# A change to a kernel

A Trainium2 kernel in raw Bass. Each change is traced through the code before it is run; then its result is given, and at the end why.

## The inputs

From the reference program:

~~~python
D_MODEL = 1024
BATCH = 1
SEQ = 256
DEPTH = 1
CHUNK = 64
HEAD_DIM = 64
N_HEADS_SB = 4
N_HEADS_CH = 8
CONV_CH = 256
CONV_WIDTH = 3
N_PREV_CHUNKS = 8
BAND = (N_PREV_CHUNKS + 1) * CHUNK
REL_CLIP = 128
Q_BLOCK = 128
D_SB = N_HEADS_SB * HEAD_DIM
D_CH = N_HEADS_CH * HEAD_DIM
D_MIX = D_SB + D_CH + CONV_CH
D_IN = 3 * D_SB + 3 * D_CH + 3 * CONV_CH
N_OUT_GROUPS = D_MIX // HEAD_DIM
D_FF = ((8 * D_MODEL // 3 + 255) // 256) * 256
EPS = 1e-6
GMLP_WIDTH = 768
GMLP_GROUPS = 4
GMLP_GROUP_DIM = GMLP_WIDTH // GMLP_GROUPS
GMLP_CHUNK = 128
HEADS_PER_GROUP = 4
DILATED_GROUPS = ((128, 1), (512, 4), (2048, 16))
N_ATTN_GROUPS = 3
N_ATTN_HEADS = N_ATTN_GROUPS * HEADS_PER_GROUP
ATTN_WIDTH = N_ATTN_HEADS * HEAD_DIM
ATTN_OUT_WIDTH = HEADS_PER_GROUP * HEAD_DIM
ATTN_BLOCK = 128
ROPE_THETA = 500000.0
ROT_DIM = HEAD_DIM // 4
N_BRANCHES = 2
IN_WIDTH = 2 * GMLP_WIDTH + 3 * ATTN_WIDTH + N_BRANCHES * D_MODEL
D_FF_2 = 2816
_drawn_inputs = setup_inputs
def setup_inputs(seed=0):
    out = dict(first_inputs(seed))
    for name, value in second_inputs(seed + 1).items():
        if name != "x":
            out[name + "_2"] = value
    return out
def setup_inputs(seed=0):
    import zlib
    import numpy as np
    out = dict(_drawn_inputs(seed))
    spreads = {}
    factors = {'q_norm_w': 4.219,
     'k_norm_w': 5.337,
     'out_norm_w': 3.388,
     'ffn_norm_w': 4.665,
     'mix_norm_g_2': 7.198,
     'gmlp_norm_g_2': 27.676,
     'ffn_norm_g_2': 16.537,
     'conv_b_2': 47.222,
     'final_norm_g_2': 8.111,
     'b_spatial_2': 3.419}
    for name, (base, spread) in spreads.items():
        noise = np.random.default_rng([zlib.crc32(name.encode()), seed]).standard_normal(out[name].shape)
        drawn = base * np.exp(spread * noise) if base else spread * noise
        out[name] = __import__('jax').numpy.asarray(drawn.astype(out[name].dtype))
    for name, factor in factors.items():
        out[name] = (out[name] * factor).astype(out[name].dtype)
    return out
~~~

## The kernel

This version passes the check below. Parts that the changes do not touch are left out, as marked.

~~~python
import concourse.bass as bass
from concourse import mybir
import numpy as np
F32 = mybir.dt.float32
F32R = mybir.dt.float32r
I32 = mybir.dt.int32
ALU = mybir.AluOpType
ACT = mybir.ActivationFunctionType
AX = mybir.AxisListType
D = 1024
FF = 2816
NF = FF // 128
KT = D // 128
EPS = 1e-6
BIG = 1.0e30
HOLD = 4
WARM = 9
LAST = 640
UNIT = 1024
# ... lines 20 to 27 stand in the diff
MAGIC = 1.5 * 2.0 ** 23
TWO_PI = 6.283185307179586
TP_HI = round(TWO_PI * 1024) / 1024
TP_LO = TWO_PI - TP_HI
PI_32 = 3.1415925
INV_FREQ = [1.0, 0.1939227432012558, 0.03760603070259094, 0.007292664609849453, 0.0014142135623842478,
            0.00027424818836152554, 5.3182957344688475e-05, 1.0313385246263351e-05]
TURNS = {8: -1.6105975943630455, 16: 2.3772461169130457, 24: -0.8939688666801969}
def split_angle(v):
    hi = round(TURNS[v] * 1024) / 1024
    return hi, TURNS[v] - hi
def ffn_steps():
    steps = [("up", 0)]
    for f in range(NF):
        steps.append(("gu" if f >= 4 else "g", f))
        if 0 <= f - 3 < NF - HOLD:
            steps.append(("dn", f - 3))
    return steps + [("dn", f) for f in range(NF - HOLD, NF)]
def merge_steps():
    steps = [("gate", d) for d in range(GATES_AHEAD)]
    for d in range(KT):
        if d + GATES_AHEAD < KT:
            steps.append(("gate", d + GATES_AHEAD))
        steps.append(("br", d))
        if 0 <= d - HOLD:
            steps.append(("out", d - HOLD))
    return steps + [("out", d) for d in range(KT - HOLD, KT)]
def weight_units():
    units = []
    def tiles(name, c0):
        units.append([(name, k, c0, 128) for k in range(KT)])
    def groups(name, cols):
        for c0, w in cols:
            per = UNIT // w
            for k in range(0, KT, per):
                units.append([(name, k + i, c0, w) for i in range(per)])
    def ffn(gate, up, up0, down):
        for what, f in ffn_steps():
            if what == "up":
                groups(up, [(up0, 512)])
            elif what == "dn":
                units.append([(down, f, 0, D)])
            else:
                tiles(gate, f * 128)
                if what == "gu":
                    tiles(up, up0 + f * 128)
    groups("w_in", GROUPS_1)
    for c0 in CONV_COLS:
        tiles("w_in", c0)
# ... lines 77 to 79 left out
    groups("w_in_2", GROUPS_2)
    for c in range(6):
        tiles("w_in_2", c * 128)
    for what, d in merge_steps():
        if what == "gate":
            for b in range(2):
                tiles("w_in_2", GATE_COLS + b * D + d * 128)
        elif what == "br":
# ... lines 88 to 96 left out
    def done(self, *name):
        self.count += 1
        self.also(*name)
        return self.sem, 1
    def also(self, *name):
        assert not name or self.value.setdefault(name, self.count) == self.count, name
    def of(self, *name):
        return self.sem, self.value[name] if self.counted else 0
    def now(self):
        return self.sem, self.count
class Waits:
    def __init__(self, engine):
        self.engine, self.had = engine, {}
    def wait_ge(self, sem, value):
        if self.had.get(sem.name, 0) < value:
            self.had[sem.name] = value
            self.engine.wait_ge(sem, value)
class Count:
    def then_inc(self, sem, value):
        return self
    def wait_ge(self, sem, value):
        return self
    def step(self, *operands, **options):
        return self
    matmul = transpose = activation = preload_act_table_set = tensor_tensor = tensor_scalar = step
    scalar_tensor_tensor = tensor_copy = tensor_reduce = tensor_tensor_reduce = reciprocal = step
    memset = affine_select = iota = dma_start = step
def flat(ap):
    return ap.rearrange("p a b -> p (a b)")
def by64(ap):
    return ap.rearrange("p (g d) -> p g d", d=64)
def over64(ap):
    return ap.unsqueeze(2).broadcast_to([128, ap.shape[1], 64])
def half_cols(hf):
    return slice(hf * 512, hf * 512 + 512)
GROUP_1 = [0, 4, 6, 10, 14]
# ... lines 133 to 139 stand in the diff
NU = 226
NR, NH, LA = 4, 7, 5
DL = [(p, t) for p in range(2) for t in (1, 0)]
def numbered(steps, u, sizes):
    plan = []
    for what, n in steps:
        plan.append((what, n, u))
        u += sizes[what]
    return plan
def ffn_plan(base):
    return numbered(ffn_steps(), base, {"up": 4, "gu": 2, "g": 1, "dn": 1})[1:]
def merge_plan():
    return numbered(merge_steps(), MERGE, {"gate": 2, "br": 1, "out": 1})
def gate_bank(f):
    return (f + 2) % 4 if f < 4 else (2 * f + 2) % 4
def two_block_program(nc, T, out):
    def at(off, name, shape, dt=F32):
        return nc.alloc_sbuf_tensor_at(name, shape, dt, offset=off)
    class Arena:
        def __init__(self, lo, hi=229360):
            self.lo, self.hi = lo, hi
        def __call__(self, name, shape, dt=F32):
            off, n = self.lo, 4
            for s in shape[1:]:
                n *= s
            grain = 512 if n >= 512 else 32
            off = (off + grain - 1) // grain * grain
# ... lines 167 to 187 left out
    xb_h, xb_l = xb[:, :, 0, :], xb[:, :, 1, :]
    first = at(xb_at, "first", [128, KT, XT + 512])
# ... lines 190 to 220 left out
    tri, negs = [at(wk_at + 512 * i, n, [128, 128]) for i, n in enumerate(("tri", "negs"))]
# ... lines 222 to 224 left out
    dgr_h, dgr_l = [at(N.lo + 1024 * i, f"dgr{p}", [128, 256], F32R) for i, p in enumerate("hl")]
# ... lines 226 to 229 left out
    sb_hl, cv_hl = [[at(o + 2048 * j, f"sq{p}{o}", [128, 512], F32R) for j, p in enumerate("hl")]
# ... lines 231 to 259 left out
    qtok = at(xa_at, "qtok", [128, 2, 768])
    ktok = at(xa_at + 6144, "ktok", [128, 2, 768])
# ... lines 262 to 274 left out
    vtok = N2("vtok", [128, 2, 768])
    zv = N2("zv", [128, 2, 768])
    rtmp = N2("rtmp", [128, 4, 96])
    uT = N2("uT", [128, 6, 256])
# ... lines 279 to 283 left out
    pb = [nc.alloc_psum_tensor(f"bank{i}", [128, 512], F32) for i in range(8)]
# ... lines 285 to 288 left out
    s_first = [semaphore(f"first{k}") for k in range(KT)]
# ... lines 290 to 299 left out
    def sync(e):
# ... lines 301 to 305 left out
        def load_to(c0, c1):
            for c in range(c0, c1 + 1):
# ... lines 308 to 310 left out
        for k in range(KT):
            e.dma_start(first[:, k, :], T["first"][k]).then_inc(s_first[k], 16)
# ... lines 313 to 346 left out
    def tensor(e):
# ... lines 348 to 356 left out
        def token_unit(u, width, k0, ts, xh, xl, banks, parity=False):
            h, l = whi[u % NH], wlo[u % NH]
            for t in ts:
                rows = slice(t, 256, 2) if parity else slice(t * 128, t * 128 + 128)
                for i in range(UNIT // width):
                    k, c = k0 + i, slice(i * width, (i + 1) * width)
                    m = mm3(pb[banks[t]][:, 0:width], xh[:, k, rows], xl[:, k, rows], h[:, c], l[:, c],
                            k == 0, k == KT - 1)
            return m
# ... lines 366 to 392 left out
        def group_1(i, n):
            width = GROUPS_1[i][1]
            banks = (2 * (i % 2), 2 * (i % 2) + 1)
            u = GROUP_1[i] + n
            w.wait_ge(*dve.of("lo", u))
            for t in range(2):
                if i >= 2 and n == 0:
                    w.wait_ge(*act.of("group", i - 2, t))
                m = token_unit(u, width, n * (UNIT // width), (t,), xa_h, xa_l, banks)
# ... lines 402 to 491 left out
        def conv_unit(n):
            u, bank = CONV + n, n % 2
            w.wait_ge(*dve.of("lo", u))
            w.wait_ge(*(act.of("group", 4, bank) if n < 2 else dve.of("conv", n - 2)))
# ... lines 496 to 572 left out
        def held_out(s, units, left, freed):
            for i, u in enumerate(units):
# ... lines 575 to 581 left out
            for i, u in enumerate(units):
# ... lines 583 to 593 left out
        def mix_1(k):
            return xb_h[:, k, :], xb_l[:, k, :], dve.of("y", k)
# ... lines 596 to 616 left out
        def ffn(n, x, base, s_in, s_out, up_freed):
            g = gated[n]
            xh, xl = x[:, :, 0, :], x[:, :, 1, :]
            for t in range(2):
                for i in range(4):
# ... lines 622 to 628 left out
                    m = token_unit(u, 512, 2 * i, (t,), xh, xl, (0, 1))
# ... lines 630 to 633 left out
            for what, f, u in ffn_plan(base):
                bank = gate_bank(f)
                if what == "dn" and f < NF - HOLD:
# ... lines 637 to 644 left out
                elif what != "dn":
# ... lines 646 to 656 left out
                        for i in range(2):
                            w.wait_ge(*act.of("ux", n, 1))
                            for j in range(2):
                                for t in range(2):
                                    c = j * 256 + t * 128
                                    m = tr(pb[i][:, c:c + 128], g.ux[t][:, (2 * i + j) * 128:(2 * i + j) * 128 + 128])
                            m.then_inc(*pe.done("upT", n, i))
                if what == "gu":
                    w.wait_ge(*dve.of("lo", u + 1))
                    w.wait_ge(*(dve.of("gate", n, 2 * (f - 4) + 1) if f < 6 else dve.of("up", n, f - 2)))
                    feature_unit(u + 1, bank + 1, x).then_inc(*pe.done("free", u + 1))
        def down(n):
            g = gated[n]
            return lambda i: (g.hh[(NF - HOLD + i) % 6], g.hl[(NF - HOLD + i) % 6], dve.of("hl", n, NF - HOLD + i))
        ffn(1, xa, FFN_1, 1, 2, lambda t: dve.of("conv", 5) if t else act.of("cv ln"))
        held_out(2, range(FFN_1 + 62, FFN_1 + 66), down(1),
                 lambda hf: dve.of("up", 1, NF - 2) if hf else dve.of("gate", 1, NF - 2))
        def group_2(i, n, ts=(0, 1)):
            width = GROUPS_2[i][1]
            banks = (2 * i % 3, (2 * i + 1) % 3)
            u, k0 = GROUP_2[i] + n, n * (UNIT // width)
            w.wait_ge(*dve.of("lo", u))
            for t in ts:
                if n == 0 and i > 0:
                    j = 2 * i + t - 3
                    w.wait_ge(*(act.of("group 2", j // 2, j % 2) if j >= 0 else dve.of("T", 2, 1, 0)))
                elif n == 0:
# ... lines 684 to 690 stand in the diff
            w.wait_ge(*freed)
            for j in range(2):
                for t in range(2):
                    c = (2 * i + j) * 128
                    m = tr(pb[bank][:, j * 256 + t * 128:j * 256 + t * 128 + 128], src[:, t, c:c + 128])
            m.then_inc(*pe.done(what, i))
        def dl_scores(m):
            p, t = DL[m]
            if m == 0:
                w.wait_ge(*dve.of("kT", 2))
                w.wait_ge(*act.of("qT", 2))
            for g in range(3):
                c = slice((0, 256, 384)[g], (256, 384, 512)[g])
                keys = slice(0, 256) if g == 0 else slice(t * 128, t * 128 + 128)
                for i in range(2):
                    r = slice(64 * i, 64 * i + 64)
                    if g == 0 and m > 0:
                        w.wait_ge(*dve.of("dl score", m - 1, i))
                    x = mm(pb[4 + 2 * i][:, c], qt[r, 2 * g + p, t * 128:t * 128 + 128], kt[r, 2 * g + p, keys], True, True)
                    if g == 2:
                        x.then_inc(*pe.done("dl score", m, i))
        def dl_probs(m):
            for i in range(2):
                bank = 5 + 2 * i
                w.wait_ge(*dve.of("dl prob", m, i))
                if m > 0:
                    w.wait_ge(*(dve.of("dl pT", m - 1, 1) if i else act.of("dl pT", m - 1, 0)))
                for b in range(4):
                    c = slice(b * 128, b * 128 + 128)
                    x = tr(pb[bank][:, c], sc[i][:, c])
                x.then_inc(*pe.done("dl T", m, i))
        def dl_out(m):
            p, t = DL[m]
            for b, (g, k) in enumerate(((0, 0), (0, 1), (1, t), (2, t))):
                for i in range(2):
                    w.wait_ge(*(dve.of("dl pT", m, 1) if i else act.of("dl pT", m, 0)))
                    c = (4 * g + 2 * p + i) * 64
                    x = mm(pb[3][64 * i:64 * i + 64, p * 256 + t * 128:p * 256 + t * 128 + 128], vtok[:, k, c:c + 64],
                           pt[i][:, b * 128:b * 128 + 128], b == 0, b == 3)
            x.then_inc(*pe.done("dl out", m))
        def token_mix(i):
            bank = 4 + i
            w.wait_ge(*(act.of("dl pT", 3, 0) if i == 1 else dve.of("dl score", 3, i // 2)))
            for c in (2 * i, 2 * i + 1):
                for t in range(2):
                    o = (c % 2) * 256 + t * 128
                    ga, gb = c * 128 // 192, (c * 128 + 64) // 192
                    if ga == gb:
                        m = mm(pb[bank][:, o:o + 128], zv[:, t, c * 128:c * 128 + 128], ws[:, ga, :], True, True)
                    else:
                        mm(pb[bank][0:64, o:o + 128], zv[:, t, c * 128:c * 128 + 64], ws[:, ga, :], True, True)
                        m = mm(pb[bank][64:128, o:o + 128], zv[:, t, c * 128 + 64:c * 128 + 128], ws[:, gb, :], True, True)
            m.then_inc(*pe.done("mixed", i))
        def u_unit(c, freed):
            u, bank = U_2 + c, (1, 0, 2, 0, 1, 2)[c]
            w.wait_ge(*dve.of("lo", u))
            w.wait_ge(*freed)
            feature_unit(u, bank, xb).then_inc(*pe.done("free", u))
        for n in range(4):
            if n == 3:
                norm_transposes(2, 1, lambda hf: dve.of("T", 2, 0, hf))
# ... lines 752 to 796 stand in the diff
        w.wait_ge(*pool.of("ws"))
        w.wait_ge(*dve.of("v norm", 1))
        for i in range(3):
            token_mix(i)
        u_unit(4, dve.of("u", 0))
        u_unit(5, dve.of("u", 2))
        for what, d, u in merge_plan():
            if what == "gate":
                for b in range(2):
                    w.wait_ge(*dve.of("lo", u + b))
                    if d == 0:
                        w.wait_ge(*dve.of("u", 4 if b else 3))
                    else:
                        w.wait_ge(*dve.of("gate sum", d - 1, b))
                    feature_unit(u + b, b, xb).then_inc(*pe.done("free", u + b))
            elif what == "br":
                h, l = whi[u % NH], wlo[u % NH]
                w.wait_ge(*dve.of("lo", u))
                w.wait_ge(*dve.of("token lo", 2))
                for k in range(KT):
                    b = k // 6
                    if k in (0, 6):
                        if d > 0:
                            w.wait_ge(*dve.of("branch", d - 1, b))
                        else:
                            w.wait_ge(*(dve.of("dl lo") if b else dve.of("u", 5)))
                    mm(pb[2 + b][:, :], h[:, k * 128:k * 128 + 128], flat(xa[:, k, :, :]), k in (0, 6), False)
                for k in range(KT):
                    m = mm(pb[2 + k // 6][:, 0:256], l[:, k * 128:k * 128 + 128], xa[:, k, 0, :], False, k in (5, 7))
                m.then_inc(*pe.done("free", u))
            elif d < KT - HOLD:
                w.wait_ge(*dve.of("lo", u))
                w.wait_ge(*dve.of("m lo", d))
                for t in range(2):
                    for hf in range(2):
                        if d == 0:
# ... lines 833 to 848 left out
        for n, (bank, c0, c1) in enumerate(((6, 0, 512), (7, 512, 768), (0, 768, 1024))):
            for i in range(HOLD):
# ... lines 851 to 854 left out
                m = mm3(pb[bank][:, 0:c1 - c0], lh[:, 128:256], ll[:, 128:256], whi[u % NH][:, c0:c1], wlo[u % NH][:, c0:c1],
                        n == 2 and i == 0, i == HOLD - 1)
            m.then_inc(*pe.done("end", n))
    def scalar(e):
        w = Waits(e)
        ready = {"unit": 4}
        def op(o, i, f, **options):
            return e.activation(o, i, f, **options)
        def copy(o, i, **options):
            return e.activation(o, i, ACT.Copy, **options)
        def hi_to(n):
            for u in range(ready["unit"], min(n, NU - 1) + 1):
                w.wait_ge(*landed(u))
                if u >= NH:
                    w.wait_ge(*pe.of("free", u - NH))
                copy(whi[u % NH][:, :], raw_of(u)).then_inc(*act.done("hi", u))
                ready["unit"] = u + 1
        e.preload_act_table_set("natural_log_exp_and_others")
        for k in range(KT):
            u, i = k // 2, k % 2
            w.wait_ge(s_first[k], 16)
            copy(xa_h[:, k, :], first[:, k, 0:256], scale=first[:, k, 256:257]).then_inc(*act.done("xhi", k))
            copy(whi[u][:, half_cols(i)], first[:, k, XT:XT + 512]).then_inc(*act.done("hi", u, i))
        hi_to(4)
        for i in range(2):
            op(xsq[:, 4 * i:4 * i + 4, :], first[:, 4 * i:4 * i + 4, 0:256], ACT.Square).then_inc(*act.done("square", i))
        hi_to(6)
        def group_1(i, dst):
            width = GROUPS_1[i][1]
            if i:
                w.wait_ge(*pool.of("rstd", 0))
            w.wait_ge(*pe.of("free", GROUP_1[i] + width // 128 - 1))
            for t in range(2):
                scaled = {"scale": rstd[:, t:t + 1]} if i else {}
                copy(dst[:, t, 0:width], pb[2 * (i % 2) + t][:, 0:width], **scaled).then_inc(*act.done("group", i, t))
# ... lines 890 to 898 left out
        def rest_high(b):
            for i in range(2):
                w.wait_ge(*dve.of("g", 2 * b + i))
                copy(L_h[i][:, :], wk[4 * i + 2][:, :]).then_inc(*act.done("Lh", 2 * b + i))
# ... lines 903 to 907 left out
        def head_squares(n, x):
            for t in range(2):
                w.wait_ge(*act.of("group", 2 + n, t))
# ... lines 911 to 918 left out
        copy(dgr_h[:, :], flat(dgr[:, :, :])).then_inc(*act.done("dgrh"))
        w.wait_ge(*pe.of("sbT", 0))
        copy(flat(qta[:, :, :]), pb[4][:, :], scale=0.125).then_inc(*act.done("sb qT"))
# ... lines 922 to 930 left out
        copy(rbc[:, :], pb[7][:, 0:256]).then_inc(*act.done("rbc"))
# ... lines 932 to 944 left out
        for hf in range(2):
            w.wait_ge(*pool.of("qkg"))
            w.wait_ge(*pe.of("chT", 0, hf))
            copy(flat(qtb[:, 2 * hf:2 * hf + 2, :]), pb[4 + hf][:, :], scale=qkg[:, 0:1]).then_inc(*act.done("ch qT", hf))
# ... lines 949 to 952 left out
        copy(sb_hl[0][:, :], sq[0][:, :]).then_inc(*act.done("sb hi"))
# ... lines 954 to 961 left out
        def conv(n, o):
# ... lines 963 to 965 left out
            copy(o, pb[n % 2][:, 256:512]).then_inc(*act.done("conv", n))
# ... lines 967 to 973 left out
        def ch_probs(h):
            w.wait_ge(*pe.of("ch T", h))
            copy(wk[4 + h % 4][:, :], pb[6 + h % 2][:, 0:384]).then_inc(*act.done("ch pT", h))
# ... lines 977 to 979 left out
        def ch_finish(g):
            w.wait_ge(*pe.of("ch yT", g))
            for b in range(2):
                k = 2 + 2 * g + b
                copy(xb_h[:, k, :], pb[2 + g][:, b * 256:b * 256 + 256],
# ... lines 985 to 990 left out
        copy(xb_h[:, 0:2, :], yt[0][:, :].rearrange("p (k t) -> p k t", k=2)).then_inc(*act.done("y", 0))
# ... lines 992 to 1020 left out
        copy(cv_hl[0][:, :], cvf[:, :]).then_inc(*act.done("cv hi"))
# ... lines 1022 to 1028 left out
        copy(xb_h[:, 6:8, :], cvy[:, :, :]).then_inc(*act.done("y", 6))
# ... lines 1030 to 1041 left out
        def transposed(s, t, dst):
            for hf in range(2):
                w.wait_ge(*pe.of("nT", s, t, hf))
                copy(dst[:, 4 * hf:4 * hf + 4, 0, t * 128:t * 128 + 128],
                     pb[2 + hf][:, :].rearrange("p (k t) -> p k t", k=4)).then_inc(*act.done("T", s, t, hf))
        def norm(s, u0, dst):
# ... lines 1048 to 1050 left out
            transposed(s, 0, dst)
# ... lines 1052 to 1054 left out
            copy(xn[:, 0:512], xn[:, 0:512], scale=rstd[:, 1:2]).then_inc(*act.done("xn", s))
            transposed(s, 1, dst)
            hi_to(u0 + 10)
        norm(1, OUT_1 + 4, xa)
        def ffn(n, base):
            g = gated[n]
            def high(f):
# ... lines 1062 to 1064 left out
                copy(g.hh[f % 6][:, :], g.hx[f % 2][:, :]).then_inc(*act.done("hh", n, f))
# ... lines 1066 to 1077 left out
            def gated_2(f):
                if n == 2:
                    w.wait_ge(*dve.of("taps", f))
                    op(g.ga[f % 2][:, :], g.ga[f % 2][:, :], ACT.Gelu).then_inc(*act.done("g", n, f))
            down_unit = {f: u for what, f, u in ffn_plan(base) if what == "dn"}
            w.wait_ge(*pe.of("up", n))
            copy(g.ux[0][:, :], pb[0][:, :]).then_inc(*act.done("ux", n, 0))
            hi_to(base + 8)
            w.wait_ge(*pe.of("free", base + 3))
            copy(g.ux[1][:, :], pb[1][:, :]).then_inc(*act.done("ux", n, 1))
            for what, f, u in ffn_plan(base):
                bank = gate_bank(f)
                if what == "dn":
# ... lines 1091 to 1095 left out
                            gated_1(3)
                        else:
                            high(f + 3)
                    continue
                hi_to(u + LA)
                if f == 4:
                    gated_2(3)
                    high(3)
                elif what == "g":
                    if f >= 2:
                        gated_2(f - 2)
                        high(f - 2)
                    if f >= 1:
                        gated_1(f - 1)
                if f == 0:
                    for i in range(2):
                        w.wait_ge(*pe.of("upT", n, i))
                        copy(flat(g.uf[:, 2 * i:2 * i + 2, :]), pb[i][:, :]).then_inc(*act.done("uf", n, i))
                w.wait_ge(*pe.of("free", u))
                copy(g.gr[f % 2][:, :], pb[bank][:, 256:512]).then_inc(*act.done("gate", n, f))
                if what == "gu":
                    hi_to(u + 1 + LA)
                    gated_1(f)
                    gated_2(f)
                    w.wait_ge(*pe.of("free", u + 1))
                    w.wait_ge(*dve.of("hl", n, f - 2))
                    copy(g.hx[f % 2][:, :], pb[bank + 1][:, 256:512]).then_inc(*act.done("up", n, f))
# ... lines 1123 to 1133 stand in the diff
                w.wait_ge(*dve.of("dl score", m, i))
                op(s, s, ACT.Exp, bias=dmin[:, n:n + 1], scale=-1.0,
                   accum_out=dden[:, n:n + 1]).then_inc(*act.done("dl exp", m, i))
        def dl_probs(m):
            w.wait_ge(*pe.of("dl T", m, 0))
            if m:
                w.wait_ge(*pe.of("dl out", m - 1))
            copy(pt[0][:, :], pb[5][:, :]).then_inc(*act.done("dl pT", m, 0))
        def u_high(c):
            w.wait_ge(*pe.of("free", U_2 + c))
            w.wait_ge(*act.of("v square", 1))
            copy(uT[:, c, :], pb[(1, 0, 2, 0, 1, 2)[c]][:, 256:512]).then_inc(*act.done("u", c))
        def token_gelu(i):
            pair = flat(uT[:, 2 * i:2 * i + 2, :])
            w.wait_ge(*dve.of("u", 2 * i + 1))
            op(pair, pair, ACT.Gelu).then_inc(*act.done("gelu", i))
        def token_high(i):
# ... lines 1151 to 1186 stand in the diff
        u_high(0)
        dl_exp(3)
        hi_to(128)
        u_high(1)
        hi_to(129)
        u_high(2)
        dl_probs(3)
        hi_to(130)
        u_high(3)
        token_gelu(0)
        token_gelu(1)
        hi_to(131)
        w.wait_ge(*pe.of("dl out", 3))
        copy(xa_h[:, 6:8, :].rearrange("p k (i a) -> p k i a", a=2),
             pb[3][:, :].rearrange("p (k a i) -> p k i a", k=2, a=2)).then_inc(*act.done("dl hi"))
        u_high(4)
        hi_to(132)
        token_high(0)
        u_high(5)
        token_gelu(2)
        def squash(d):
            w.wait_ge(*dve.of("gate sum", d, 1))
            op(sg[d % 4][:, :], sg[d % 4][:, :], ACT.Sigmoid).then_inc(*act.done("squash", d))
        out_unit = {d: u for what, d, u in merge_plan() if what == "out"}
        for what, d, u in merge_plan():
            if what == "gate":
                for b in range(2):
# ... lines 1214 to 1221 left out
                    copy(sg[d % 4][:, 256 * b:256 * b + 256], pb[b][:, 256:512]).then_inc(*act.done("gate sum", d, b))
            elif what == "br":
# ... lines 1224 to 1227 left out
                for b in range(2):
                    if d:
                        w.wait_ge(*dve.of("m", d - 1))
                    copy(mt[:, 256 * b:256 * b + 256], pb[2 + b][:, 256:512]).then_inc(*act.done("branch", d, b))
# ... lines 1232 to 1234 left out
                copy(mh[d % 6][:, :], mx[d % 2][:, :]).then_inc(*act.done("mh", d))
# ... lines 1236 to 1246 left out
        for hf in range(2):
            c = half_cols(hf)
            copy(xn[:, c], xn[:, c], scale=rstd[:, 0:1]).then_inc(*act.done("end", 0, hf))
# ... lines 1250 to 1254 left out
        copy(last[:, LAST:D], last[:, LAST:D], scale=rstd[:, 1:2]).then_inc(*act.done("end", 1, 1))
# ... lines 1256 to 1258 left out
    def vector(e):
# ... lines 1260 to 1278 left out
        def join(o, bank, copied):
            w.wait_ge(*copied)
            return tt(o, pb[bank][:, 0:256], o, ALU.add)
        e.memset(ones[:, :], 1.0).then_inc(*dve.done("ones"))
        for k in range(KT):
            u, i = k // 2, k % 2
            w.wait_ge(*act.of("xhi", k))
            low_gain(xa_l[:, k, :], first[:, k, 0:256], first[:, k, 256:257], xa_h[:, k, :]).then_inc(*dve.done("xlo", k))
            w.wait_ge(*act.of("hi", u, i))
            c = half_cols(i)
            low(wlo[u][:, c], first[:, k, XT:XT + 512], whi[u][:, c]).then_inc(*dve.done("lo", u, i))
# ... lines 1290 to 1334 left out
        for t in range(2):
            w.wait_ge(*act.of("group", 0, t))
# ... lines 1337 to 1380 left out
        def conv(n, o):
            join(o, n % 2, act.of("conv", n)).then_inc(*dve.done("conv", n))
        def ch_score(h):
# ... lines 1384 to 1388 left out
            for c0, c1, m0, t in ((0, 256, 0, 1), (256, 384, 128, 0)):
                i = (h // 4) * 8 + t * 4 + h % 4
                e.tensor_tensor_reduce(s[:, c0:c1], pb[bank][:, c0:c1], bias[:, h, m0:256], -1.0, BIG, ALU.add, ALU.min,
# ... lines 1392 to 1425 left out
        def ch_finish(g):
            w.wait_ge(*act.of("y", 3 + 2 * g))
            for b in range(2):
                k = 2 + 2 * g + b
                low_gain(xb_l[:, k, :], pb[2 + g][:, b * 256:b * 256 + 256], vec[:, V_ON + k:V_ON + k + 1],
                         xb_h[:, k, :]).then_inc(*dve.done("y", k))
# ... lines 1432 to 1436 left out
        low(xb_l[:, 0:2, :], yt[0][:, :].rearrange("p (k t) -> p k t", k=2), xb_h[:, 0:2, :]).then_inc(*dve.done("y", 0))
# ... lines 1438 to 1474 left out
        low(xb_l[:, 6:8, :], cvy[:, :, :], xb_h[:, 6:8, :]).then_inc(*dve.done("y", 6))
# ... lines 1476 to 1486 left out
        def transposed(s, t, dst):
            for hf in range(2):
                k, o = slice(4 * hf, 4 * hf + 4), slice(t * 128, t * 128 + 128)
                w.wait_ge(*act.of("T", s, t, hf))
                low(dst[:, k, 1, o], pb[2 + hf][:, :].rearrange("p (k t) -> p k t", k=4),
                    dst[:, k, 0, o]).then_inc(*dve.done("T", s, t, hf))
        def norm(s, u0, slot, landed_rows, dst):
# ... lines 1494 to 1503 left out
            transposed(s, 0, dst)
# ... lines 1505 to 1509 left out
            transposed(s, 1, dst)
            lo_to(u0 + 10)
        norm(1, OUT_1 + 4, 0, 1, xa)
        def ffn(n, base):
# ... lines 1514 to 1531 left out
            for what, f, u in ffn_plan(base):
                bank = gate_bank(f)
                if what == "dn":
# ... lines 1535 to 1545 left out
                elif what == "g":
# ... lines 1547 to 1550 left out
                join(g.gr[f % 2][:, :], bank, act.of("gate", n, f)).then_inc(*dve.done("gate", n, f))
                if what == "gu":
                    x, ga = g.hx[f % 2][:, :], g.ga[f % 2][:, :]
                    lo_to(u + 1 + LA)
                    tap(f)
                    join(x, bank + 1, act.of("up", n, f)).then_inc(*dve.done("up", n, f))
                    w.wait_ge(*act.of("g", n, f))
                    w.wait_ge(*dve.now())
                    tt(x, x, ga, ALU.mult).then_inc(*dve.done("x", n, f))
            low_product(NF - 1)
        ffn(1, FFN_1)
        norm(2, FFN_1 + 62, 1, 1, xb)
        def dl_scores(m):
            p, t = DL[m]
            for i in range(2):
                s, n = sc[i][:, :], 2 * m + i
                w.wait_ge(*pool.of("dmask"))
                if m:
                    w.wait_ge(*pe.of("dl T", m - 1, i))
                w.wait_ge(*pe.of("dl score", m, i))
                e.tensor_tensor_reduce(s, pb[4 + 2 * i][:, :], flat(dmask[:, t, :, :]), 1.0, BIG, ALU.add, ALU.min,
                                       dmin[:, n:n + 1]).then_inc(*dve.done("dl score", m, i))
            for i in range(2):
                s, n = sc[i][:, :], 2 * m + i
                w.wait_ge(*act.of("dl exp", m, i))
                e.reciprocal(drec[:, n:n + 1], dden[:, n:n + 1]).then_inc(*dve.done())
                w.wait_ge(*dve.now())
                ts(s, s, drec[:, n:n + 1], None, ALU.mult).then_inc(*dve.done("dl prob", m, i))
        def dl_probs(m):
            w.wait_ge(*pe.of("dl T", m, 1))
            if m:
                w.wait_ge(*pe.of("dl out", m - 1))
            e.tensor_copy(pt[1][:, :], pb[7][:, :]).then_inc(*dve.done("dl pT", m, 1))
        def u_join(c):
            join(uT[:, c, :], (1, 0, 2, 0, 1, 2)[c], act.of("u", c)).then_inc(*dve.done("u", c))
        def token_read(i):
            y = yy[i]
            w.wait_ge(s_bb, 16)
            w.wait_ge(*pe.of("mixed", i))
            for c in (2 * i, 2 * i + 1):
                o = slice((c % 2) * 256, (c % 2) * 256 + 256)
                m = stt(y[:, o].rearrange("p (t s) -> p t s", t=2), pb[4 + i][:, o].rearrange("p (t s) -> p t s", t=2),
                        vec[:, V_GG + c:V_GG + c + 1], bb[:, c, :].unsqueeze(1).broadcast_to([128, 2, 128]), ALU.mult, ALU.add)
                m.then_inc(*(dve.done("mixed", i) if c % 2 else dve.done()))
        def token_product(i):
            w.wait_ge(*act.of("gelu", i))
            w.wait_ge(*dve.of("mixed", i))
            tt(yy[i][:, :], yy[i][:, :], flat(uT[:, 2 * i:2 * i + 2, :]), ALU.mult).then_inc(*dve.done("token", i))
        def token_low(i):
            w.wait_ge(*act.of("token", i))
            low(xa_l[:, 2 * i:2 * i + 2, :], yy[i][:, :].rearrange("p (k t) -> p k t", k=2),
                xa_h[:, 2 * i:2 * i + 2, :]).then_inc(*dve.done("token lo", i))
        lo_to(117)
        for i, bank in enumerate((7, 4, 5)):
            w.wait_ge(*pe.of("kT", i))
            e.tensor_copy(kt[:, 2 * i:2 * i + 2, :].rearrange("p c (a i) -> p c a i", a=2),
                          pb[bank][:, :].rearrange("p (c i a) -> p c a i", c=2, a=2)).then_inc(*dve.done("kT", i))
        lo_to(118)
        dl_scores(0)
        lo_to(120)
        dl_probs(0)
        lo_to(121)
        dl_scores(1)
        lo_to(123)
        dl_probs(1)
        lo_to(124)
        dl_scores(2)
        lo_to(126)
        dl_probs(2)
        w.wait_ge(*pool.of("v root"))
        for t in range(2):
            ts(zv[:, t, :], zv[:, t, :], vst[:, 4 + t:5 + t], None, ALU.mult).then_inc(*dve.done("v norm", t))
# ... lines 1623 to 1629 left out
        dl_probs(3)
# ... lines 1631 to 1645 left out
        for what, d, u in merge_plan():
            if what == "gate":
                for b in range(2):
# ... lines 1649 to 1655 left out
                    join(sg[d % 4][:, 256 * b:256 * b + 256], b, act.of("gate sum", d, b)).then_inc(*dve.done("gate sum", d, b))
            elif what == "br":
                x = mx[d % 2][:, :]
                lo_to(u + LA)
                for b in range(2):
                    join(mt[:, 256 * b:256 * b + 256], 2 + b, act.of("branch", d, b)).then_inc(*dve.done("branch", d, b))
# ... lines 1662 to 1680 left out
        for n, (bank, c0, c1) in enumerate(((6, 0, 512), (7, 512, 768), (0, 768, 1024))):
            c, added = slice(c0, c1), slice(c0, D) if n == 1 else slice(c0, c1)
            w.wait_ge(*pe.of("end", n))
            tt(xres[:, 1, added], pb[bank][:, 0:added.stop - c0], xres[:, 1, added], ALU.add).then_inc(*dve.done("res", 4, 1, n))
# ... lines 1685 to 1693 left out
    def gpsimd(e):
# ... lines 1695 to 1782 left out
        r_, c_, h1, h0, m1, m0, big, small, n_, x_ = [ang[:, i, :] for i in range(10)]
# ... lines 1784 to 1800 left out
        nearest(h1, r_, 2.0 ** -16)
        take(c_, r_, h1, 65536.0)
        nearest(m1, c_, 1.0 / 256)
        take(m0, c_, m1, 256.0)
        step(h0, h1, 1.0, None, ALU.mult)
        nearest(h1, h0, 1.0 / 256)
        take(h0, h0, h1, 256.0)
        parts = ((m1, 8), (h0, 16), (h1, 24))
        step(big, m1, 0.0, None, ALU.mult)
        step(small, m1, 0.0, None, ALU.mult)
        for b, v in parts:
            hi, lo = split_angle(v)
            take(big, big, b, -hi)
            take(small, small, b, -lo)
        nearest(n_, big, 1.0 / TWO_PI)
        take(big, big, n_, TP_HI)
        take(small, small, n_, TP_LO)
        nearest(n_, m0, 1.0 / TWO_PI)
        take(m0, m0, n_, TP_HI)
        take(m0, m0, n_, TP_LO)
        plus(big, big, small)
        plus(r_, big, m0)
        nearest(n_, r_, 1.0 / TWO_PI)
        take(r_, r_, n_, TP_HI)
        take(r_, r_, n_, TP_LO)
        step(r_, r_, PI_32, -PI_32, ALU.min, ALU.max)
        step(c_, r_, 0.0, None, ALU.max)
        step(x_, r_, 0.0, None, ALU.min)
        plus(c_, x_, c_, ALU.subtract)
        w.wait_ge(*pool.now())
# ... lines 1831 to 1841 stand in the diff
                cos, sin = [rope[:, t, j, :].unsqueeze(1).broadcast_to([128, n, 8]) for j in range(2)]
                m = [rtmp[:, j, 0:8 * n].rearrange("p (h d) -> p h d", d=8) for j in range(4)]
                w.wait_ge(*pool.now())
                tt(m[0], x1, cos, ALU.mult).then_inc(*pool.done())
                tt(m[1], x2, sin, ALU.mult).then_inc(*pool.done())
                tt(m[2], x1, sin, ALU.mult).then_inc(*pool.done())
                tt(m[3], x2, cos, ALU.mult).then_inc(*pool.done())
# ... lines 1849 to 1857 stand in the diff
        inv_sqrt(vst[:, 4:6], vst[:, 2:4], 2).then_inc(*pool.done("v root"))
        root(3, 0)
        root(3, 1)
        root(4, 0)
        w.wait_ge(*act.of("sq", 4, 1, 1))
        ts(ss[:, 5:6], ss[:, 2:3], ss[:, 3:4], EPS, ALU.add, ALU.add).then_inc(*pool.done("most"))
        w.wait_ge(*dve.of("total"))
        inv_sqrt(rstd[:, 1:2], mean[:, 1:2], 1).then_inc(*pool.done("rstd", 4, 1))
    for program in (sync, tensor, scalar, vector, gpsimd):
        program(Count())
    for steps in (pe, act, dve, pool):
        steps.count, steps.counted = 0, True
    with nc.Block() as block:
        @block.sync
        def _(e):
            sync(e)
        @block.tensor
        def _(e):
            tensor(e)
        @block.scalar
        def _(e):
            scalar(e)
        @block.vector
        def _(e):
            vector(e)
        @block.gpsimd
        def _(e):
            gpsimd(e)
def host_layout(I):
# ... lines 1887 to 1890 left out
    for u, pieces in enumerate(units):
        c = 0
        for name, k, c0, n in pieces:
            m = I[name][0]
            w[u // 2, :, u % 2, c:c + n] = m[k * 128:k * 128 + 128, c0:c0 + n]
# ... lines 1896 to 1902 left out
    first = np.zeros((KT, 128, XT + 512), np.float32)
    first[:, :, 0:256] = x.reshape(256, KT, 128).transpose(1, 2, 0)
    first[:, :, 256] = I["attn_norm_w"][0].reshape(KT, 128)
    first[:, :, XT:] = w[0:2].reshape(2, 128, 4, 512).transpose(0, 2, 1, 3).reshape(KT, 128, 512)
    vec = np.concatenate([tiles(I["out_norm_w"][0]), qk, taps1,
                          tiles(I["gmlp_norm_g_2"][0]), taps2, tiles(I["conv_b_2"][0])], axis=1)
    return {
        "first": first,
# ... lines 1911 to 1936 left out
~~~

## The check

Each version is built for the chip and then run in the instruction-level simulator with its race detector on. The run must end, and the outputs must be finite and agree with the reference within bounds. A version can fail by a data race, a semaphore race, a deadlock, NaN or inf, wrong values, a read of memory that it has not written, or a refusal by the build. The simulator fills memory that was never written with NaN and refuses most reads of bytes that still belong to an earlier tile.

## Change 1, to the kernel above

~~~diff
--- before.py
+++ after.py
@@ -20,8 +20,7 @@
 XT = 264
 GROUPS_1 = [(0, 512), (512, 256), (768, 512), (1280, 512), (1792, 512)]
 CONV_COLS = [2560, 2816, 2688, 2944, 2304, 2432]
-GROUPS_2 = [(1536, 512), (2048, 256), (2304, 512), (2816, 256), (3072, 512), (3584, 256),
-            (768, 512), (1280, 256)]
+GROUPS_2 = [(1536, 512), (2048, 512), (2560, 512), (3072, 512), (3584, 256), (768, 512), (1280, 256)]
 GATES_AHEAD = 2
 GATE_COLS = 3840
 V_ON, V_QK, V_CW, V_GG, V_C2, V_CB, V_N = 0, 8, 10, 16, 22, 88, 110
@@ -133,7 +132,7 @@
 CONV = 18
 OUT_1 = 24
 FFN_1 = 32
-GROUP_2 = [98, 102, 104, 108, 110, 114, 116, 120]
+GROUP_2 = [98, 102, 106, 110, 114, 116, 120]
 U_2 = 122
 MERGE = 128
 FFN_2 = 160
@@ -684,7 +683,7 @@
                     w.wait_ge(*(dve.of("up", 1, NF - 1) if t else dve.of("gate", 1, NF - 1)))
                 if i == 0:
                     w.wait_ge(*dve.of("T", 2, t, n // 2))
-                m = token_unit(u, width, k0, (t,), xb_h, xb_l, banks, i in (4, 5))
+                m = token_unit(u, width, k0, (t,), xb_h, xb_l, banks, i in (3, 4))
             if ts != (0,):
                 m.then_inc(*pe.done("free", u))
         def qk_transposes(src, what, i, bank, freed):
@@ -752,45 +751,43 @@
             group_2(0, n, (0,))
         for n in range(4):
             group_2(0, n, (1,))
-        group_2(1, 0)
-        group_2(1, 1)
+        for n in range(4):
+            group_2(1, n)
         for n in range(4):
             group_2(2, n)
         w.wait_ge(*pool.of("q", 1))
         for i in range(3):
             qk_transposes(qtok, "qT", i, 4 + i, dve.of("res", 2, i // 2, i % 2))
-        group_2(3, 0)
-        group_2(3, 1)
         for n in range(3):
-            group_2(4, n)
+            group_2(3, n)
         w.wait_ge(*pool.of("k2", 1))
         qk_transposes(ktok, "kT", 0, 7, dve.of("res", 2, 1, 1))
         qk_transposes(ktok, "kT", 1, 4, act.of("qT", 0))
         qk_transposes(ktok, "kT", 2, 5, act.of("qT", 1))
-        group_2(4, 3)
+        group_2(3, 3)
         dl_scores(0)
+        group_2(4, 0)
+        group_2(4, 1)
+        dl_probs(0)
         group_2(5, 0)
-        group_2(5, 1)
-        dl_probs(0)
-        group_2(6, 0)
-        w.wait_ge(*act.of("group 2", 5, 1))
+        w.wait_ge(*act.of("group 2", 4, 1))
         w.wait_ge(*dve.of("T", 2, 1, 1))
         dl_out(0)
         dl_scores(1)
-        group_2(6, 1)
-        group_2(6, 2)
+        group_2(5, 1)
+        group_2(5, 2)
         dl_probs(1)
-        group_2(6, 3)
+        group_2(5, 3)
         dl_out(1)
         dl_scores(2)
-        group_2(7, 0)
-        group_2(7, 1)
+        group_2(6, 0)
+        group_2(6, 1)
         dl_probs(2)
-        u_unit(0, act.of("group 2", 6, 1))
+        u_unit(0, act.of("group 2", 5, 1))
         dl_out(2)
         dl_scores(3)
-        u_unit(1, act.of("group 2", 7, 1))
-        u_unit(2, act.of("group 2", 7, 0))
+        u_unit(1, act.of("group 2", 6, 0))
+        u_unit(2, act.of("group 2", 6, 1))
         dl_probs(3)
         u_unit(3, dve.of("u", 1))
         dl_out(3)
@@ -1123,11 +1120,13 @@
             high(NF - 1)
         ffn(1, FFN_1)
         norm(2, FFN_1 + 62, xb)
-        def group_2(i, dst, c0, func=ACT.Copy):
+        def group_2(i, func, *parts):
             width = GROUPS_2[i][1]
             w.wait_ge(*pe.of("free", GROUP_2[i] + width // 128 - 1))
-            for t in range(2):
-                op(dst[:, t, c0:c0 + width], pb[(2 * i + t) % 3][:, 0:width], func).then_inc(*act.done("group 2", i, t))
+            for p, (dst, c0, c1, b0) in enumerate(parts):
+                for t in range(2):
+                    op(dst[:, t, c0:c1], pb[(2 * i + t) % 3][:, b0:b0 + c1 - c0], func).then_inc(
+                        *(act.done("group 2", i, t) if p == len(parts) - 1 else act.done("first part", i, t)))
         def dl_exp(m):
             for i in range(2):
                 s, n = sc[i][:, :], 2 * m + i
@@ -1151,36 +1150,34 @@
             w.wait_ge(*dve.of("token", i))
             copy(xa_h[:, 2 * i:2 * i + 2, :], yy[i][:, :].rearrange("p (k t) -> p k t", k=2)).then_inc(*act.done("token", i))
         hi_to(106)
-        group_2(0, qtok, 0)
-        hi_to(108)
-        group_2(1, qtok, 512)
-        hi_to(112)
-        group_2(2, ktok, 0)
+        group_2(0, ACT.Copy, (qtok, 0, 512, 0))
+        hi_to(110)
+        group_2(1, ACT.Copy, (qtok, 512, 768, 0), (ktok, 0, 256, 256))
+        hi_to(114)
+        group_2(2, ACT.Copy, (ktok, 256, 768, 0))
         for i in range(3):
             w.wait_ge(*pe.of("qT", i))
             copy(qt[:, 2 * i:2 * i + 2, :].rearrange("p c (a i) -> p c a i", a=2),
                  pb[4 + i][:, :].rearrange("p (c i a) -> p c a i", c=2, a=2), scale=-0.125).then_inc(*act.done("qT", i))
-        hi_to(114)
-        group_2(3, ktok, 512)
         hi_to(118)
-        group_2(4, vtok, 0)
+        group_2(3, ACT.Copy, (vtok, 0, 512, 0))
         dl_exp(0)
         hi_to(120)
-        group_2(5, vtok, 512)
+        group_2(4, ACT.Copy, (vtok, 512, 768, 0))
         dl_probs(0)
         hi_to(121)
         dl_exp(1)
         hi_to(123)
         dl_probs(1)
         hi_to(124)
-        group_2(6, zv, 0, ACT.Gelu)
+        group_2(5, ACT.Gelu, (zv, 0, 512, 0))
         dl_exp(2)
         hi_to(126)
-        group_2(7, zv, 512, ACT.Gelu)
+        group_2(6, ACT.Gelu, (zv, 512, 768, 0))
         dl_probs(2)
         for t in range(2):
-            w.wait_ge(*act.of("group 2", 7, t))
             w.wait_ge(*act.of("group 2", 6, t))
+            w.wait_ge(*act.of("group 2", 5, t))
             op(flat(uT[:, 3 * t:3 * t + 3, :]), zv[:, t, :], ACT.Square, scale=768.0 ** -0.5,
                accum_out=vst[:, t:t + 1]).then_inc(*act.done("v square", t))
         hi_to(127)
@@ -1831,11 +1828,10 @@
         ts(c_, c_, TWO_PI / 4, None, ALU.add).then_inc(*pool.done("angles"))
         root(2, 0)
         root(2, 1)
-        def rotate(what, x, h0, h1, groups):
+        def rotate(what, x, h0, h1, copied):
             n = h1 - h0
             w.wait_ge(*act.of("rope", 1))
-            for i in groups:
-                w.wait_ge(*act.of("group 2", i, 1))
+            w.wait_ge(*copied)
             for t in range(2):
                 x3 = by64(x[:, t, :])[:, h0:h1, :]
                 x1, x2 = x3[:, :, 0:8], x3[:, :, 8:16]
@@ -1849,9 +1845,9 @@
                 w.wait_ge(*pool.now())
                 tt(x1, m[0], m[1], ALU.subtract).then_inc(*pool.done())
                 tt(x2, m[2], m[3], ALU.add).then_inc(*pool.done(what, t))
-        rotate("q", qtok, 0, 12, (0, 1))
-        rotate("k1", ktok, 0, 8, (2,))
-        rotate("k2", ktok, 8, 12, (3,))
+        rotate("q", qtok, 0, 12, act.of("first part", 1, 1))
+        rotate("k1", ktok, 0, 4, act.of("group 2", 1, 1))
+        rotate("k2", ktok, 4, 12, act.of("group 2", 2, 1))
         w.wait_ge(*act.of("v square", 1))
         ts(vst[:, 2:4], vst[:, 0:2], EPS, None, ALU.add).then_inc(*pool.done())
         w.wait_ge(*pool.now())
~~~

### Trace

**Step 1. The hunks.**
- GROUPS_2: eight column groups become seven. The second becomes (2048,512) and the third (2560,512).
- GROUP_2: the unit bases become [98,102,106,110,114,116,120].
- Tensor `group_2`: parity moves from (4,5) to (3,4).
- Tensor order: the calls are renumbered. The `freed` arguments of `u_unit(0..2)` become (5,1), (6,0), (6,1). The wait before `dl_out(0)` becomes (4,1).
- Scalar `group_2`: copies now come as parts, with a new name "first part".
- Scalar order: `hi_to` targets and group calls are renumbered; the Square waits become (6,t), (5,t).
- Pool `rotate`: takes one wait. Key heads are split 0-4 and 4-12.

**Step 2. Do the units still number correctly?**
`groups` puts `UNIT // w` row tiles in a unit. Width 512 gives 4 units and width 256 gives 2. The list 4,4,4,4,2,4,2 sums to 24, starting at 98: 98, 102, 106, 110, 114, 116, 120, then 122. That is `U_2 = 122`. The columns tile without a gap: 1536, 2048, 2560, 3072, 3584 to 3840, and 768, 1280 to 1536. This agrees.

**Step 3. Parity and the split copy.**
Columns from 3072 are the values, at indices 3 and 4, so `i in (3, 4)` keeps the even and odd rows on them. Group 1 holds q 512-767 in bank columns 0-255 and k 0-255 in 256-511. The parts `(qtok, 512, 768, 0), (ktok, 0, 256, 256)` read `[b0:b0 + c1 - c0]`, that is 0:256 and 256:512. Group 2 fills ktok 256-767. Every ktok and qtok column is written once. Each matmul output is at most 512 fp32, one bank.

**Step 4. When is a bank released after a split copy?**
"group 2",1,t is recorded only by the last part, issued after both first parts. ScalarE is strict FIFO by the Trainium skill's TensorE page, so that count covers both reads of bank t.

**Step 5. Banks inside `group_2`.**
`banks = (2 * i % 3, (2 * i + 1) % 3)`:

- i=0: (0,1)
- i=1: (2,0)
- i=2: (1,2)
- i=3: (0,1)
- i=4: (2,0)
- i=5: (1,2)
- i=6: (0,1)

The wait is `j = 2 * i + t - 3`, the previous user of the same bank.
First trip, i=1: t=0 has j=-1 and waits on T(2,1,0), the last reader of bank 2. t=1 has j=0, so (0,0) frees bank 0.
Middle trip, i=3: (1,1) frees bank 0 and (2,0) frees bank 1.
Last trip, i=6: (4,1) frees bank 0 and (5,0) frees bank 1.
All match.

**Step 6. Does any new order deadlock?**
ScalarE: `group_2(0)` needs free 101. `hi_to(110)` needs free 103, whose units need T(2,1,0) and (0,0) for their banks, both already behind. `group_2(1)` needs free 105, and high 105 exists after `hi_to(106)`. `hi_to(114)` needs free 107, behind (0,1) and (1,0). `hi_to(118)` needs free 111, behind the qT transposes, which need Pool's "q" and an earlier "res". `group_2(3)` needs free 113, after the kT transposes. Those need "k2", which needs (2,1), and act qT 0 and 1, all done.
VectorE's `lo_to(117)` needs highs up to 117, which come before that point on ScalarE. `group_2(4)` on ScalarE needs free 115, and `group_2(5,0)` needs (3,1) and (4,0). No cycle appears in the printed lines; the low part's own waits are left out.

**Step 7. Rotations.**
"q" waits on `act.of("first part", 1, 1)`, which follows all of group 0 and the q part. "k1" takes heads 0-3, ktok columns 0-255, after (1,1). "k2" takes heads 4-11, after (2,1), using 64 of the 96 columns of `rtmp`. While "k1" runs, ScalarE writes ktok 256-767, which are disjoint bytes. Writing ktok one group earlier is still after free 105, and TensorE finished reading xa in `ffn(1, ...)` before that in program order, its matmuls completing in that order.

**Step 8. `dl_out(0)`.**
The wait is on (4,1), the last copy into vtok columns 512-767. The earlier value copies stand before it on ScalarE. This closes.

**Step 9. Do the u units still land on released banks?**
`u, bank = U_2 + c, (1, 0, 2, 0, 1, 2)[c]` is untouched by the diff, and so are `u_high` and `u_join`, which read the same tuple.
In the old order, i=6 had (0,1) and i=7 had (2,0). So bank 1 was freed by (6,1), bank 0 by (7,1) and bank 2 by (7,0), matching the tuple.
Now i=5 has (1,2) and i=6 has (0,1). The last group on bank 1 is (6,1), on bank 0 (6,0), on bank 2 (5,1).
The new arguments:
- c=0, bank 1, waits on (5,1), which frees bank 2.
- c=1, bank 0, waits on (6,0), correct.
- c=2, bank 2, waits on (6,1), later than (5,1), therefore enough.

The new waits fit a tuple starting 2, 0, 1; the tuple still starts 1, 0, 2. So unit 122 writes bank 1 after `group_2(6, 1)` left its sum there.

**Step 10. Does anything else order that write after the ScalarE read?**
The read is `op(dst[:, t, c0:c1], pb[(2 * i + t) % 3][...])` with i=6, t=1, so pb[1][:,0:256], gelu into zv 512-767. It needs free 121 and stands after `dl_exp(2)` and `hi_to(126)`.
On TensorE, between free 121 and `u_unit(0)` stands only `dl_probs(2)`. It waits on "dl prob" (2,i), which rests on "dl exp" (2,i), and on "dl pT" of m=1. All of these come before the ScalarE group 6 copies.
`u_unit(0)` then waits on lo 122, whose high half was made before `hi_to(123)`, and on (5,1), which is before `dl_exp(2)`. None implies (6,1). `feature_unit` is left out, but takes only a unit, a bank and an operand; no awaited name reaches it.
So TensorE may write bank 1 while or before ScalarE reads it. The Trainium skill's PSUM page says the hardware neither arbitrates nor stalls such a bank access; it raises a collision, and the reader mostly gets wrong data.

**Step 11. The remaining users.**
`u_unit(3)` on bank 0 waits for dve u 1, `u_unit(4)` on bank 1 for u 0, and `u_unit(5)` on bank 2 for u 2. These agree with the old tuple. The Square waits on (6,t) and (5,t) cover zv. No other printed line uses index 7 of the groups.

**Step 12. Weighing.**
The unit numbers, the split copy and the rotations hold. One fault remains: `u_unit(0, act.of("group 2", 5, 1))` writes bank 1 with no order against the ScalarE read of group 6, t=1. The missing edge exists on every schedule, so the race detector should report it. Wrong zv values could follow, but the unordered access is met first. The forecast is a data race on PSUM bank 1.

Verdict before the run: it fails with a data race (chance of passing: 4 in 100).

### Result

The version failed with a data race.

~~~text
PsumBankConflict: PSUM bank conflict (core 0): Activation READ(bank1) and the earlier PE WRITE(bank1) both use PSUM bank 1, partitions 0-31, and nothing orders them: the earlier instruction is PE instruction #1999 and engine Activation is only synchronized with PE instructions through #1979.
Prior Instruction I-2698 :  PE Matmult out=[dt.float32@bank1_set:[[512, 128], [1, 256]]] in=[dt.float32r@xb_77_set+1536:[[4096, 128], [1, 256]], dt.float32r@wlo3_70_set+384:[[1024, 128], [1, 128]]] start_tensor_calc=False stop_tensor_calc=False tile_size=(128, 128) tile_position=(0, 0) 
Current Instruction I-5065 : ACT Activation out=[dt.float32@zv_214_set+1280:[[1536, 128], [1, 256]]] in=[dt.float32@bank1_set:[[512, 128], [1, 256]], 0, 1, 0] func=ActivationFunctionType.Gelu  update:S[s_act]++1
~~~

## Trying a fix

Steps 9 and 10 found this fault: `PE Matmult` #1999, writing `bank1` from `wlo3` (122 % 7 = 3), is `u_unit(0)`; the Gelu read into `zv` is group 6, t=1. That Activation knows PE only through #1979, and `u_unit(0)` awaited only (5,1).

~~~diff
--- before.py
+++ after.py
@@ -784,5 +784,5 @@
         group_2(6, 1)
         dl_probs(2)
-        u_unit(0, act.of("group 2", 5, 1))
+        u_unit(0, act.of("group 2", 6, 1))
         dl_out(2)
         dl_scores(3)
~~~

Waiting for (6,1) puts the bank 1 write after its last ScalarE read. That read needs free 121, `dl_exp(2)` and highs through 126, whose slots need free 119 at most; TensorE issues all of these before `u_unit(0)`, so no cycle appears. Banks 0 and 2 stay covered by (6,0) and (6,1), and the later u and merge waits keep the old tuple. The left-out lines, and whatever the stopped run never reached, carry the remaining risk. Chance of passing: 94 in 100.

The patched version passed the check.

The run confirms that the (6,1) wait gives the missing order, and the deadlock check held; the patched version was not run on a chip. The patch cures the fault. The cause says "`u_unit(0)` awaited only (5,1)"; it also awaited `dve.of("lo", 122)`, which orders nothing here. The try's "TensorE issues all of these" holds for the units only: `dl_exp(2)` and the high copies are ScalarE's work, and the TensorE counts that they need come before `u_unit(0)`. The wait of `u_unit(2)` on (6,1) is stricter than bank 2 needs.

## Why change 1 failed

A TensorE write that reuses a PSUM bank must be ordered after every earlier read by another engine of that bank in the same 32-partition quadrants, whichever group the read belongs to; here both accesses cover all 128 partitions. Before the change, (6,1) was also the last copy out of bank 1, so `u_unit(0)` was covered; with seven groups, (5,1) frees bank 2 instead. The Trainium skill's PSUM page says the hardware does not arbitrate such pairs, so the kernel could go wrong on a chip too (not run).

The trace in hindsight. The forecast was right, by the true cause. Step 9 decided it, setting the new waits against the unchanged tuple; step 10 showed that no other wait orders the write.

Two slips, both in step 10. The first: "whose high half was made before `hi_to(123)`". `hi_to(121)` stops at unit 121, so unit 122 is copied by `hi_to(123)` itself. That still stands before `dl_exp(2)`, so the conclusion holds. The second: "All of these come before the ScalarE group 6 copies". VectorE's "dl prob" (2,i) comes after "dl exp" (2,i) and is not ordered against those copies. It does not wait for them either, so it still implies nothing about (6,1).

Step 10 also leaned on the left-out `feature_unit`; the message settles that it added no order. Step 6 left VectorE's left-out waits open; the patched version, with the same order of calls, ran to its end in the simulator. Step 12's wrong `zv` values were not seen, since the failing run stopped at the conflict.

To carry over. When a change alters the number or the order of the groups that rotate through PSUM banks, recompute the last user of each bank, and compare every later hard-coded bank with the bank that its wait actually frees.
